# A change to a kernel

A Trainium2 kernel in raw Bass for eight cores. Each change is traced through the code before it is run; then its result is given, and at the end why.

## The inputs

From the reference program:

~~~python
D_MODEL = 2048
BATCH = 8
SEQ = 2048
DEPTH = 2
N_A_LAYERS = DEPTH // 2
N_B_LAYERS = DEPTH - N_A_LAYERS
NH_A = 8
DK_A = D_MODEL // 2 // NH_A
DV_A = D_MODEL // NH_A
QK_A = NH_A * DK_A
V_A = NH_A * DV_A
CONV_A = 4
CHUNK = 64
A_IN_COLS = 2 * QK_A + 3 * V_A + 2 * NH_A
NH_B = 16
DH_B = 128
W_B = NH_B * DH_B
QBLOCK = 128
ALPHA = (2.0 * DEPTH) ** 0.25
BETA = (8.0 * DEPTH) ** -0.25
LN_EPS = 1e-5
kernel_name = "yoco_mlstm_stickbreaking_hybrid"
def setup_inputs(seed: int = 0) -> dict:
    key = jax.random.key(seed)
    ks = jax.random.split(key, 16)
    f32 = jnp.float32
    nrm = lambda k, shape: jax.random.normal(k, shape, f32)
    x = nrm(ks[0], (BATCH, SEQ, D_MODEL))
    a_w_in = nrm(ks[1], (N_A_LAYERS, D_MODEL, A_IN_COLS)) * D_MODEL ** -0.5
    i_bias = 0.1 * nrm(ks[2], (N_A_LAYERS, NH_A))
    f_bias = jnp.linspace(3.0, 6.0, NH_A, dtype=f32)[None, :] + 0.1 * nrm(ks[3], (N_A_LAYERS, NH_A))
    a_gate_b = jnp.concatenate([i_bias, f_bias], axis=-1)
    a_conv_w = nrm(ks[4], (N_A_LAYERS, CONV_A, 2 * QK_A)) * CONV_A ** -0.5
    a_conv_b = 0.01 * nrm(ks[5], (N_A_LAYERS, 2 * QK_A))
    a_head_g = 1.0 + 0.02 * nrm(ks[6], (N_A_LAYERS, V_A))
    a_w_out = nrm(ks[7], (N_A_LAYERS, V_A, D_MODEL)) * (V_A ** -0.5) * BETA
    a_ln_g = 1.0 + 0.02 * nrm(ks[8], (N_A_LAYERS, D_MODEL))
    a_ln_b = 0.02 * nrm(ks[9], (N_A_LAYERS, D_MODEL))
    kv_w = nrm(ks[10], (D_MODEL, 2 * W_B)) * D_MODEL ** -0.5
    b_w_in = nrm(ks[11], (N_B_LAYERS, D_MODEL, 2 * W_B)) * D_MODEL ** -0.5
    b_w_out = nrm(ks[12], (N_B_LAYERS, W_B, D_MODEL)) * (W_B ** -0.5) * BETA
    b_ln_g = 1.0 + 0.02 * nrm(ks[13], (N_B_LAYERS, D_MODEL))
    b_ln_b = 0.02 * nrm(ks[14], (N_B_LAYERS, D_MODEL))
    return {"x": x, "a_w_in": a_w_in, "a_gate_b": a_gate_b, "a_conv_w": a_conv_w, "a_conv_b": a_conv_b,
            "a_head_g": a_head_g, "a_w_out": a_w_out, "a_ln_g": a_ln_g, "a_ln_b": a_ln_b,
            "kv_w": kv_w, "b_w_in": b_w_in, "b_w_out": b_w_out, "b_ln_g": b_ln_g, "b_ln_b": b_ln_b}
~~~

## The kernel

This version passes the check below. Parts that the changes do not touch are left out, as marked.

~~~python
import contextlib
import math
import numpy as np
import concourse.bass as bass
import concourse.mybir as mybir
from concourse.bass_utils import run_bass_kernel_spmd
F32 = mybir.dt.float32
BF16 = mybir.dt.bfloat16
AF = mybir.ActivationFunctionType
ALU = mybir.AluOpType
AX = mybir.AxisListType
S = 2048
D = 2048
KC = 16
NT = 16
# ... lines 16 to 22 left out
K = 1024
SCALE = 128.0 ** -0.5
STRETCH = [(0, (0,)), (1, (1, 0)), (2, (2, 1)), (2, (0,)), (3, (3, 2)), (3, (1, 0))]
NST = NH_B * 6 * 4
ATJ = [0, 4, 12, 0, 4, 12]
# ... lines 28 to 42 left out
class Plan:
    def __init__(self):
        self.ev = []
        self.qk = []
# ... lines 47 to 56 left out
        self.gbank, self.vbank, self.slot, self.slotof = [], [], {}, {}
        self.busy, self.ring, self.slots = {}, 0, 19
        self.build()
    def e(self, *a):
        self.ev.append(a)
# ... lines 62 to 64 left out
    def bank(self):
        self.ring += 1
        return (self.ring - 1) % 7
    def qk_block(self, h, w, tb, first=False):
# ... lines 69 to 81 left out
    def flush_silu(self):
        while self.pend:
            j = self.pend.pop(0)
            self.sil.append(j)
            self.e("silu", j)
    def abreast(self, gens):
        for _ in range(4):
            for g in gens:
                next(g)
    def g_tile(self, m, first=False):
        self.gbank.append(self.bank() if first else (1, 7)[m % 2])
        for c in range(0, KC, 4):
# ... lines 94 to 110 stand in the diff
        for m in range(NT, NN):
            if m % NT == 0:
                self.e("hgs", m // NT)
            yield from self.g_tile(m)
            yield from self.v_tile(m)
# ... lines 116 to 180 left out
        for _ in range(2 if X == "B" and t == NT - 1 else 1):
# ... lines 182 to 185 left out
    def ldx(self, X, t):
# ... lines 187 to 190 left out
        for hf in range(2):
            xq = o["xq"] if X == "A" else o["q"]
            slot = f"{X}x{t % 3}{hf}{xq}"
# ... lines 194 to 206 left out
        for _ in range(n):
# ... lines 208 to 266 left out
        for _ in range(n):
# ... lines 268 to 271 left out
    def build(self):
        e = self.e
        self.out = {X: dict(banks=[1, 2, 3, 7] if X == "A" else [4, 5, 6], ev=None, fin=[], defer=False, loaded=-1,
# ... lines 275 to 279 left out
        heads = [(h, w) for h in range(2) for w in range(2)]
        e("ldhg", 0)
        e("ldhg", 1)
# ... lines 283 to 293 stand in the diff
                        pass
                    if x:
# ... lines 296 to 303 stand in the diff
            if tb == 3:
                self.pieces += [("ldqk", h, w, p) for h in (2, 3) for w in range(2) for p in range(2)]
            tiles = range(4 * tb, 4 * tb + 4)
            if tb == 0:
                self.abreast([self.g_tile(m, True) for m in tiles])
                gens = [self.v_tile(m, True) for m in tiles]
                for _ in range(2):
                    for g in gens:
                        next(g)
            else:
# ... lines 314 to 323 stand in the diff
        qks, gvs = self.qk_stream(), self.gv_stream()
        ktr = 0
        woa = {0: (14, 30), 1: (4, 92)}
        for i in range(2):
            e("ktr", i)
        e("sc", 0)
# ... lines 330 to 400 left out
    def cross(self):
# ... lines 402 to 405 left out
        mm = lambda cols: cols / 2400 + 0.0025
        head = sum(cost(n) for n in range(24))
        own = sum(2 * mm(w) for n in range(24) for _, _, w in lane(n)[5])
# ... lines 409 to 489 left out
cst pools constants are written
iv vectors constants are written
u ACT copies of q/k blocks, three each and two in the last token block
# ... lines 493 to 499 stand in the diff
g PE has an o/z tile in its bank
ge ACT has the tanh and silu of an o/z tile
gt DVE has an o/z tile's product
vp PE has a v tile in its bank
ve ACT has a v tile in VX
gm POOL has an o/z tile's product times the head norm's scale
hg POOL has halved the scale of a head's norm
sc PE has a chunk's scores
stm DVE has a chunk's weighted scores
kp ACT has a chunk's weighted keys
num PE has a chunk's numerators
st PE has a chunk's state update
c32 DVE has the new state
cb ACT has the new state in bf16
# ... lines 514 to 516 left out
pj PE has a cross projection block in its bank
# ... lines 518 to 541 left out
        self.eng, self.sem, self.seen = eng, sem, {}
    def wait_ge(self, name, v):
        if v > self.seen.get(name, 0):
            self.seen[name] = v
            self.eng.wait_ge(self.sem(name), v)
def build():
    nc = bass.Bass("TRN2", target_bir_lowering=False)
    dt_in = lambda name, shape: nc.dram_tensor(name, shape, F32, kind="ExternalInput").ap()
    x_in = dt_in("x", [S, D])
    xT_in = dt_in("xT", [4, 128, KC, 512])
    a_qk = dt_in("a_qk", [16, 128, KC, 128])
    a_qk0 = dt_in("a_qk0", [4, 128, 4, 512])
# ... lines 554 to 560 stand in the diff
    a_ln_g = dt_in("a_ln_g", [1, D])
    a_ln_b = dt_in("a_ln_b", [1, D])
    b_wp = dt_in("b_wp", [64, 128, KC, 128])
    b_wo = dt_in("b_wo", [4, 128, KC, 512])
    b_ln_g = dt_in("b_ln_g", [1, D])
    b_ln_b = dt_in("b_ln_b", [1, D])
    y_out = nc.dram_tensor("y", [S, D], F32, kind="ExternalOutput").ap()
    mid_a = nc.dram_tensor("mid_a", [NT, 128, KC, 128], BF16).ap()
    mid_b = nc.dram_tensor("mid_b", [8, 128, KC, 256], BF16).ap()
    plan = Plan()
    with contextlib.ExitStack() as es:
        M = es.enter_context(nc.sbuf_tensor("M", [128, 207 * 512], BF16))
        PS = [es.enter_context(nc.psum_tensor(f"PS{i}", [128, 512], F32)) for i in range(8)]
        sems = {}
        def sem(name):
            if name not in sems:
                sems[name] = es.enter_context(nc.semaphore("s_" + name))
            return sems[name]
# ... lines 579 to 585 left out
        class Bump:
            def __init__(self, lo, hi):
                self.p, self.hi = lo, hi
            def __call__(self, cols, dt=BF16):
                lo = self.p
                self.p += (cols * (2 if dt == BF16 else 4) + 31) // 32 * 32
                assert self.p <= self.hi, (self.p, self.hi)
                return mv(lo, cols, dt)
        def w16(lo, cols):
            return mv(lo, KC * cols).rearrange("p (c n) -> p c n", c=KC)
        al = Bump(205 * K + 640, 207 * K)
# ... lines 597 to 600 left out
        LS = [al(4, F32) for i in range(2)]
# ... lines 602 to 606 left out
        XTv = mv(0, 4 * KC * 512).rearrange("p (b c j) -> p b c j", b=4, c=KC)
        WAG = [w16((64 + 24 * i) * K, 512) for i in range(2)]
        WAV = [w16((80 + 24 * i) * K, 256) for i in range(2)]
        WQK = [w16((112 + 4 * i) * K, 128) for i in range(4)]
        QT = mv(160 * K, 8 * 512).rearrange("p (b j) -> p b j", b=8)
        KT = mv(168 * K, 8 * 512).rearrange("p (b j) -> p b j", b=8)
        al = Bump(176 * K, 205 * K + 640)
        UB = [al(515, F32) for i in range(2)]
        ACC = [al(512, F32) for i in range(2)]
        VX = [al(VW) for i in range(4)] + [mv(160 * K - 1600 * (i + 1), VW) for i in range(15)]
# ... lines 617 to 624 left out
        CB = al(VW)
        STM = [al(128) for i in range(2)]
        KP = [al(128) for i in range(2)]
        WW = al(128, F32)
        FL = al(128, F32)
# ... lines 630 to 641 stand in the diff
        TMP = al(128, F32)
        SMX = al(2, F32)
        ROW = al(512, F32)[0:1, :].rearrange("p (a b) -> p a b", a=4)
# ... lines 645 to 648 left out
        WOA = [w16(lo * K, 512) for lo in (128, 144, 64, 112)]
        MIDL = [w16((80 + 4 * i) * K, 128) for i in range(2)]
        WR = [w16(lo, 128) for lo in (168 * K, 172 * K, 192 * K + 512, 196 * K + 512)]
        kb = lambda x: mv(x * K, 512)
# ... lines 653 to 657 left out
        AT = mv(85 * K, 20 * 512).rearrange("p (j q) -> p j q", j=20)
# ... lines 659 to 661 left out
        al = Bump(200 * K + 512, 205 * K + 640)
# ... lines 663 to 665 left out
        A = [mv((105 + 2 * i) * K, 1024) for i in range(4)] + [al(1024)]
        al = Bump(176 * K, 192 * K + 512)
# ... lines 668 to 696 left out
        def tensor():
            pe, P_ = Engine(nc.tensor, sem), nc.tensor
            held = {}
            def take(bank, kind, x):
                was, y = held.get(bank, (None, 0))
                held[bank] = (kind, x)
                if was == "qk":
                    pe.wait_ge("u", ucum[y + 1])
                elif was == "ca":
                    pe.wait_ge("ca", y)
                elif was == "g":
# ... lines 708 to 713 stand in the diff
                    pe.wait_ge("oa", 6 * y + 5)
                elif was == "st":
                    pe.wait_ge("c32", sts(y))
# ... lines 717 to 727 left out
            def xt_in(tb, c):
                pe.wait_ge(f"d_xt{c // 4 % 2}" if tb == 0 else f"d_xt{c // 8}", 16 * (c // 8 + 1) if tb == 0 else 32 + 16 * tb)
            def qk(j, lo, hi):
                h, w, tb = plan.qk[j]
                s = (2 * h + w) % 4
                bank = plan.qkbank[j]
                if lo == 0:
                    take(bank, "qk", j)
                    if h >= 2:
                        pe.wait_ge(f"d_wqk{s}", 32 * (h // 2))
                for c in range(lo, hi):
                    xt_in(tb, c)
                    if h < 2:
                        pe.wait_ge(f"d_wq0{c // 4 % 2}", 16 * (c // 8 + 1))
                    mm = P_.matmul(PS[bank][:, :], lhsT=WQK[s][:, c, :], rhs=XTv[:, tb, c, :],
# ... lines 743 to 771 stand in the diff
            def g(m, lo, hi):
                h, t = m // NT, m % NT
                bank = plan.gbank[m]
                if lo == 0:
                    take(bank, "g", m)
                    if h:
                        pe.wait_ge(f"d_wag{h % 2}", 128 * ((h + 1) // 2))
                for c in range(lo, hi):
                    if h == 0:
                        pe.wait_ge(f"d_g0{c // 4 % 2}", 16 * (c // 8 + 1))
                    mm = P_.matmul(PS[bank][:, :], lhsT=XTv[:, t // 4, c, (t % 4) * 128:(t % 4 + 1) * 128],
                                   rhs=WAG[h % 2][:, c, :], start=(c == 0), stop=(c == KC - 1))
                if hi == KC:
                    mm.then_inc(sem("g"), 1)
            def v(m, lo, hi):
                h, t = m // NT, m % NT
                bank = plan.vbank[m]
                if lo == 0:
                    take(bank, "v", m)
                    if h:
# ... lines 792 to 800 stand in the diff
                h, t, b, sl, col = blk(n)
                take(0, "sc", n)
                for w in range(2):
                    pe.wait_ge("silu", silord[plan.qkord[h, w, t // 4]] + 1)
                P_.matmul(PS[0][:, 0:128], lhsT=KT[:, b, sl], rhs=QT[:, b, sl], start=True, stop=True).then_inc(sem("sc"), 1)
            def st(n):
# ... lines 807 to 812 left out
                mm = P_.matmul(PS[nb][:, 0:257], lhsT=STM[n % 2], rhs=VX[plan.slot[n]], start=True, stop=(t == 0))
                if t > 0:
                    pe.wait_ge("cb", sts(n - 1))
                    mm = P_.matmul(PS[nb][:, 0:257], lhsT=QT[:, b, sl], rhs=CB, start=False, stop=True)
                mm.then_inc(sem("num"), 1)
                if t < NT - 1:
                    take(6, "st", n)
                    pe.wait_ge("kp", n + 1)
                    P_.matmul(PS[6][:, 0:257], lhsT=KP[n % 2], rhs=VX[plan.slot[n]], start=True, stop=True).then_inc(sem("st"), 1)
            def om(X, q, lo, hi):
                t, nb = q // 4, q % 4
                bank = plan.ombank[X][q]
# ... lines 825 to 832 left out
                for c in range(lo, hi):
# ... lines 834 to 843 left out
                    mm = P_.matmul(PS[bank][:, :], lhsT=lhsT, rhs=rhs, start=(c == 0), stop=(c == KC - 1))
                if hi == KC:
                    mm.then_inc(sem(X + "om"), 1)
            def pj(j, lo, hi):
                h, kind, tb = plan.pj[j]
                u = 4 * h + "KQVZ".index(kind)
                bank = plan.pjbank[j]
# ... lines 851 to 855 left out
                for c in range(lo, hi):
                    mm = P_.matmul(PS[bank][:, :], lhsT=WR[u % 4][:, c, :], rhs=XTv[:, tb, c, :],
                                   start=(c == 0), stop=(c == KC - 1))
                if hi == KC:
                    mm.then_inc(sem("pj"), 1)
            def fz(n):
                h, _, gq, i, diag, parts, w = lane(n)
                pe.wait_ge("pk", kqvs[pjord[h, "Q", gq]])
                for p, (b, lo, wp) in enumerate(parts):
                    f = FZ0[n] + p
                    take(f % 3, "fz", f)
                    pe.wait_ge("pk", kqvs[pjord[h, "K", b]])
                    P_.matmul(PS[f % 3][:, 0:wp], lhsT=QTb[gq][h % 2][:, i * 128:(i + 1) * 128],
                              rhs=KTb[b][h % 2][:, 0:wp], start=True, stop=True).then_inc(sem("zf"), 1)
            def av(g, p):
                h, s, gq, _, diag, parts, _ = lane(4 * g + 3)
                z, b = 4 * h + gq, parts[p][0]
                bank = (3, 7)[z % 2]
                first, own = p == 0 and s != 3 and s != 5, diag and p == len(parts) - 1
                if first:
                    take(bank, "mix", z)
# ... lines 877 to 879 left out
                for j in range(4):
                    f0 = j * 128 if own else 0
                    mm = P_.matmul(PS[bank][:, f0:512], lhsT=VVb[b][h % 2][:, j, :], rhs=AT[:, ATJ[s] + 4 * p + j, f0:512],
# ... lines 883 to 889 stand in the diff
                    own[name](*a)
        def scalar():
            ac, A_ = Engine(nc.scalar, sem), nc.scalar
            def qkx(j):
                h, w, tb = plan.qk[j]
                bank, u, hl = plan.qkbank[j], j % 2, (2 * h + w) % 4
                ac.wait_ge("acc", 4 * (j - 1))
                if tb == 0:
                    ac.wait_ge("iv", 5)
                    A_.copy(out=UB[u][:, 0:3], in_=Z3[:, 0:3]).then_inc(sem("u"), 1)
                else:
                    ac.wait_ge("u", ucum[plan.qkord[h, w, tb - 1] + 1])
                    A_.copy(out=UB[u][:, 0:3], in_=HALO[:, hl, :]).then_inc(sem("u"), 1)
                ac.wait_ge("qk", j + 1)
                A_.copy(out=UB[u][:, 3:515], in_=PS[bank][:, :]).then_inc(sem("u"), 1)
                if tb < 3:
                    ac.wait_ge("u", ucum[j] + 1)
                    A_.copy(out=HALO[:, hl, :], in_=PS[bank][:, 509:512]).then_inc(sem("u"), 1)
            def silu(j):
                h, w, tb = plan.qk[j]
                b = (4 * h + tb) % 8
                ac.wait_ge("acc", 4 * (j + 1))
                if h >= 2:
# ... lines 913 to 926 stand in the diff
                p, x = m % 2, plan.slot[m]
                ac.wait_ge("g", m + 1)
                ac.wait_ge("gt", m - 1)
                ac.wait_ge("oa", 6 * before(m) + 6)
                A_.activation(out=GT[x], in_=PS[plan.gbank[m]][:, 0:256], func=AF.Tanh, scale=0.5)
                A_.activation(out=GZ[p], in_=PS[plan.gbank[m]][:, 256:512], func=AF.Silu).then_inc(sem("ge"), 1)
            def vx(m):
                x, y = plan.slot[m], before(m)
                ac.wait_ge("vp", m + 1)
                if y >= 0 and y % NT < NT - 1:
                    ac.wait_ge("st", sts(y))
                elif y >= 0:
                    ac.wait_ge("num", y + 1)
                A_.copy(out=VX[x][:, 0:256], in_=PS[plan.vbank[m]][:, 0:256]).then_inc(sem("ve"), 1)
            def kp(n):
# ... lines 942 to 944 left out
                ac.wait_ge("ca", 3)
                if n >= 2:
                    ac.wait_ge("st", sts(n - 2))
                A_.activation(out=KP[n % 2], in_=KN[i % 2][:, n % 4, :], func=AF.Copy, scale=WW[:, col:col + 1]).then_inc(sem("kp"), 1)
            def st(n):
                h, t, b, sl, col = blk(n)
                if t < NT - 1:
                    ac.wait_ge("c32", sts(n))
                    ac.wait_ge("num", n + 1)
                    ac.wait_ge("ca", 5)
                    A_.activation(out=CB, in_=C32, func=AF.Copy, scale=DB[:, col + 8:col + 9]).then_inc(sem("cb"), 1)
            def ob(n):
# ... lines 957 to 959 left out
                A_.activation(out=MK[n % 3], in_=HB[p], func=AF.Copy, scale=SS[p][:, 2:3]).then_inc(sem("mk"), 1)
            def norm(X, t):
# ... lines 962 to 965 left out
                for hf in range(2):
                    seg = SCR[X][t % 3][hf]
                    A_.activation(out=seg, in_=seg, func=AF.Identity, bias=LS[p][:, 3:4],
                                  scale=LS[p][:, 1:2]).then_inc(sem(X + "xn"), 1)
            def fin(X, t, hf):
                if X == "A":
                    ac.wait_ge("Afin", 2 * (2 * t + hf) + 2)
                    ac.wait_ge(f"d_x1t{t % 2}", 16 * (t // 2))
                    if t == 0:
                        ac.wait_ge("vp", NN)
                    A_.copy(out=XB[t % 2][:, hf * 1024:(hf + 1) * 1024], in_=SCR[X][t % 3][hf]).then_inc(sem("Axb"), 1)
            def px(j):
                h, kind, tb = plan.pj[j]
                bank = plan.pjbank[j]
# ... lines 980 to 993 left out
                elif kind == "K":
                    ac.wait_ge("zf", 40 * (h - 1))
                    A_.copy(out=KTb[tb][h % 2], in_=PS[bank][:, :]).then_inc(sem("pk"), 1)
                else:
                    ac.wait_ge("zf", 40 * (h - 1) + (4, 12, 24, 0)[tb])
                    A_.copy(out=QTb[tb][h % 2], in_=PS[bank][:, :]).then_inc(sem("pk"), 1)
            def fz(n):
                parts, w = lane(n)[5:]
                for p, (b, lo, wp) in enumerate(parts):
# ... lines 1003 to 1005 left out
                    A_.activation(out=U[n % 2][:, 1024 - w + lo:1024 - w + lo + wp], in_=PS[f % 3][:, 0:wp], func=AF.Sigmoid,
                                  scale=-SCALE).then_inc(sem("us"), 1)
            def car(n):
                s, gq, i = lane(n)[1:4]
                w = lane(n)[6]
                if s in (2, 4):
                    ac.wait_ge("sn", n + 1)
                    A_.copy(out=CAR[gq - 2][:, i:i + 1], in_=P[n % 2][:, 1024 - w:1025 - w]).then_inc(sem("car"), 1)
            def crossinit():
                ac.wait_ge("ci", 3)
            own = dict(qkx=qkx, silu=silu, gate1=gate1, gate5=gate5, gx=gx, vx=vx, kp=kp, st=st, ob=ob, norm=norm,
# ... lines 1017 to 1020 left out
        def vector():
# ... lines 1022 to 1032 left out
            def qkx(j):
                h, w, tb = plan.qk[j]
                u, ch = j % 2, 8 * w + h
                wk = lambda k: PRT[:, k * 16 + ch:k * 16 + ch + 1]
                ve.wait_ge("d_par", 32)
                ve.wait_ge("u", ucum[j + 1])
                if j >= 2:
                    ve.wait_ge("silu", silord[j - 2] + 1)
                V.tensor_scalar(out=ACC[u], in0=UB[u][:, 3:515], scalar1=wk(3), scalar2=PRT[:, 64 + ch:65 + ch],
                                op0=ALU.mult, op1=ALU.add).then_inc(sem("acc"), 1)
                for x, k in enumerate((2, 1, 0)):
# ... lines 1044 to 1062 stand in the diff
            def gate4():
                ve.wait_ge("cp", 4)
                ve.wait_ge("iv", 4)
# ... lines 1066 to 1078 stand in the diff
                ve.wait_ge("ca", 2)
                V.tensor_tensor(out=TMP, in0=AA, in1=PS[7][:, 0:128], op=ALU.subtract).then_inc(sem("cv"), 1)
                V.tensor_tensor(out=BP, in0=BP, in1=PS[7][:, 0:128], op=ALU.subtract).then_inc(sem("cv"), 1)
                ve.wait_ge("ca", 4)
                V.tensor_scalar(out=FL, in0=FL, scalar1=1e18, scalar2=None, op0=ALU.min).then_inc(sem("cv"), 1)
            def gx(m):
                p, x = m % 2, plan.slot[m]
                ve.wait_ge("ge", m + 1)
                V.scalar_tensor_tensor(out=GT[x], in0=GT[x], scalar=1.0, in1=GZ[p],
                                       op0=ALU.add, op1=ALU.mult).then_inc(sem("gt"), 1)
            def sc(n):
                h, t, b, sl, col = blk(n)
                ve.wait_ge("sc", n + 1)
                ve.wait_ge("ca", 3)
# ... lines 1093 to 1095 left out
            def st(n):
# ... lines 1097 to 1099 left out
                ve.wait_ge("st", sts(n))
# ... lines 1101 to 1103 left out
                else:
                    ve.wait_ge("ca", 5)
                    ve.wait_ge("c32", sts(n) - 1)
                    V.scalar_tensor_tensor(out=C32, in0=C32, scalar=DB[:, col:col + 1], in1=PS[6][:, 0:257],
                                           op0=ALU.mult, op1=ALU.add).then_inc(sem("c32"), 1)
            def oa(n):
                h, t, b, sl, col = blk(n)
                p, nb = n % 2, 4 + n % 2
# ... lines 1112 to 1118 stand in the diff
                V.tensor_scalar(out=ss(0), in0=PS[nb][:, 256:257], scalar1=ss(4), scalar2=RT_EPS,
                                op0=ALU.max, op1=ALU.mult).then_inc(sem("oa"), 1)
                V.bn_aggr(out=BMV[p], in_=BST[p]).then_inc(sem("oa"), 1)
# ... lines 1122 to 1124 left out
                V.scalar_tensor_tensor(out=HB[p], in0=PS[nb][:, 0:256], scalar=BMV[p][:, 0:1], in1=GT[plan.slot[n]],
                                       op0=ALU.subtract, op1=ALU.mult).then_inc(sem("oa"), 1)
                V.scalar_tensor_tensor(out=ss(1), in0=ss(0), scalar=ss(0), in1=BMV[p][:, 1:2],
                                       op0=ALU.mult, op1=ALU.add).then_inc(sem("oa"), 1)
            def ev(X, q):
# ... lines 1130 to 1132 left out
                _, slot, v = plan.xld[X][t, nb // 2]
                ve.wait_ge("d_" + slot, v)
                V.scalar_tensor_tensor(out=seg, in0=seg, scalar=ALPHA, in1=PS[plan.ombank[X][q]][:, :],
                                       op0=ALU.mult, op1=ALU.add).then_inc(sem(X + "ev"), 1)
                ve.wait_ge(X + "ev", 2 * q + 1)
                V.bn_stats(out=STATS[t % 2][:, nb * 6:(nb + 1) * 6], in_=seg).then_inc(sem(X + "ev"), 1)
            def norm(X, t):
# ... lines 1140 to 1146 left out
                V.tensor_scalar(out=ls(0), in0=MV[p][:, 1:2], scalar1=LN_EPS, scalar2=None, op0=ALU.add).then_inc(sem(X + "nm"), 1)
            def fin(X, t, hf):
# ... lines 1149 to 1151 left out
                if X == "B" and t == NT - 1:
# ... lines 1153 to 1157 left out
                    for k in range(2):
                        ks, kb = slice(512 * k, 512 * k + 512), slice(hf * 1024 + 512 * k, hf * 1024 + 512 * k + 512)
                        V.scalar_tensor_tensor(out=seg[:, ks], in0=seg[:, ks], scalar=LS[t % 2][:, 1:2], in1=LNB[X][:, kb],
                                               op0=ALU.mult, op1=ALU.add).then_inc(sem("Bfin"), 1)
# ... lines 1162 to 1166 left out
                V.tensor_tensor(out=seg, in0=seg, in1=LNB[X][:, hs], op=ALU.add).then_inc(sem(X + "fin"), 1)
            def crossinit():
                for q in range(NT):
                    for hf in range(2):
                        _, slot, v = plan.yst["A"][q, hf]
                        ve.wait_ge("d_" + slot, v)
# ... lines 1173 to 1206 left out
            def mix(z):
# ... lines 1208 to 1212 left out
                    dst = MID0[:, :, h, :]
                else:
                    dst = MS[z % 3]
# ... lines 1216 to 1222 stand in the diff
                    own[name](*a)
        def load_x(q, X, t):
            for hf in range(2):
                _, slot, v = plan.xld[X][t, hf]
                if t >= 3:
                    _, yslot, yv = plan.yst[X][t - 3, hf]
# ... lines 1229 to 1231 left out
                if X == "B":
# ... lines 1233 to 1238 left out
                    _, yslot, yv = plan.yst["A"][t, hf]
# ... lines 1240 to 1242 left out
                elif t <= 2:
# ... lines 1244 to 1247 left out
                    q.wait_ge("st", sts(NN - 1))
                q.eng.dma_start(out=SCR[X][t % 3][hf], in_=(x_in if X == "A" else y_out)[t * 128:(t + 1) * 128, hf * 1024:(hf + 1) * 1024]).then_inc(sem("d_" + slot), 16)
        def store_y(q, X, t, hf):
            _, slot, v = plan.yst[X][t, hf]
            if X == "B" and t == NT - 1:
                for k in range(2):
                    q.wait_ge("Bfin", 4 * t + 3 * hf + 2 + k)
                    lo = hf * 1024 + 512 * k
                    q.eng.dma_start(out=y_out[t * 128:(t + 1) * 128, lo:lo + 512], in_=SCR[X][t % 3][hf][:, 512 * k:512 * k + 512]).then_inc(sem("d_" + slot), 16)
                return
            q.wait_ge(X + "fin", 2 * (2 * t + hf) + 2)
            if X == "B":
                _, xslot, xv = plan.xld["B"][t, hf]
                q.wait_ge("d_" + xslot, xv)
            q.eng.dma_start(out=y_out[t * 128:(t + 1) * 128, hf * 1024:(hf + 1) * 1024], in_=SCR[X][t % 3][hf]).then_inc(sem("d_" + slot), 16)
        def gpsimd():
            po, G = Engine(nc.gpsimd, sem), nc.gpsimd
            G.memset(ONE32, 1.0).then_inc(sem("cst"), 1)
# ... lines 1266 to 1270 left out
            def ldqk(h, w, p):
                s, c = (2 * h + w) % 4, slice(8 * p, 8 * p + 8)
                po.wait_ge("qk", plan.qkord[h - 2, w, 3] + 1)
                G.dma_start(out=WQK[s][:, c, :], in_=a_qk[8 * w + h][:, c, :]).then_inc(sem(f"d_wqk{s}"), 16)
            def ldxt(tb, x, c, n):
                G.dma_start(out=XTv[:, tb, c:c + n, :], in_=xT_in[tb][:, c:c + n, :]).then_inc(sem(f"d_xt{x % 2}"), 16)
            def ldg(h, p):
                if p < 8:
                    if h >= 2:
                        po.wait_ge("g", NT * (h - 1))
                    c = slice(2 * p, 2 * p + 2)
                    G.dma_start(out=WAG[h % 2][:, c, :], in_=a_g[h][:, c, :]).then_inc(sem(f"d_wag{h % 2}"), 16)
# ... lines 1283 to 1288 stand in the diff
            for c in range(4):
                if c >= 2:
                    po.wait_ge(f"d_xt{c % 2}", 16)
                ldxt(0, c, 4 * c, 4)
# ... lines 1293 to 1299 stand in the diff
                else:
                    po.wait_ge(f"d_g0{c % 2}", 16)
# ... lines 1302 to 1308 stand in the diff
                        po.wait_ge(f"d_v0{x}", 16)
                    else:
                        po.wait_ge(f"d_xt{x}", 16 + 16 * tb)
# ... lines 1312 to 1315 left out
            def hgs(h):
                po.wait_ge(f"d_hg{h % 2}", 16 * (h // 2 + 1))
                G.tensor_scalar(out=HGR[h % 2], in0=HGR[h % 2], scalar1=0.5, scalar2=None, op0=ALU.mult).then_inc(sem("hg"), 1)
            def gx(m):
                h, x = m // NT, plan.slot[m]
                po.wait_ge("gt", m + 1)
                po.wait_ge("hg", h + 1)
                G.tensor_tensor(out=GT[x], in0=GT[x], in1=HGR[h % 2], op=ALU.mult).then_inc(sem("gm"), 1)
            def oa(n):
                p = n % 2
                po.wait_ge("iv", 3)
                po.wait_ge("oa", 6 * n + 6)
# ... lines 1328 to 1336 stand in the diff
                    po.wait_ge("st", sts(n))
                elif nb == 3:
                    po.wait_ge("qk", 64)
# ... lines 1340 to 1342 left out
                G.dma_start(out=WOA[nb][:, c, :], in_=a_wo[nb][:, c, :]).then_inc(sem(f"d_woa{nb}"), 16)
            def norm(X, t):
                p = t % 2
                po.wait_ge(X + "nm", 2 * t + 2)
                G.tensor_tensor(out=LS[p][:, 1:2], in0=LS[p][:, 0:1], in1=NH, op=ALU.pow).then_inc(sem(X + "nrs"), 1)
                po.wait_ge(X + "nrs", 2 * t + 1)
                G.tensor_tensor(out=LS[p][:, 3:4], in0=LS[p][:, 2:3], in1=LS[p][:, 1:2], op=ALU.mult).then_inc(sem(X + "nrs"), 1)
            def ldwr(u, p):
# ... lines 1351 to 1362 left out
                G.dma_start(out=WR[u % 4][:, c, :], in_=b_wp[u][:, c, :]).then_inc(sem(f"d_wr{u % 4}"), 16)
            def gate(z, after):
                po.wait_ge("sg", z + 1)
                po.wait_ge("sb", after)
                G.tensor_tensor(out=SZ[z % NSZ], in0=SZ[z % NSZ], in1=ZC, op=ALU.mult).then_inc(sem("sz"), 1)
            def ldwob(i, p):
                nb, q = i // 4, i % 4
                if i < 11:
                    po.wait_ge("ci", 3)
                    po.wait_ge("Aom", 64)
                    G.dma_start(out=WOB[i][:, p, :], in_=b_wo[nb][:, q * 4 + p, :]).then_inc(sem("d_wob0"), 16)
                else:
                    po.wait_ge("pj", pjord[(NH_B - 1, "Z", 1) if i == 15 else (NH_B - 1, "KQVZ"[i - 11], 3)] + 1)
                    G.dma_start(out=WOB[i][:, p, :], in_=b_wo[nb][:, q * 4 + p, :]).then_inc(sem(f"d_wob{nb}"), 16)
# ... lines 1377 to 1380 left out
            def ldlnb(p):
                po.wait_ge("pj", len(plan.pj))
                hs = slice(1024 * (p % 2), 1024 * (p % 2) + 1024)
                G.dma_start(out=(LNG, LNB)[p // 2]["B"][:, hs], in_=(b_ln_g, b_ln_b)[p // 2][:, hs].partition_broadcast(128)).then_inc(sem("d_Bln"), 16)
# ... lines 1385 to 1409 left out
            own = dict(hgs=hgs, gx=gx, oa=oa, ldg=ldg, ldqk=ldqk, ldwoa=ldwoa, norm=norm, ldwr=ldwr, gate=gate, ldwob=ldwob, preload=preload, ldlnb=ldlnb,
# ... lines 1411 to 1414 left out
        def sync():
            sp, Q = Engine(nc.sync, sem), nc.sync
            Q.dma_start(out=PRT, in_=a_par).then_inc(sem("d_par"), 16)
            Q.dma_start(out=GB, in_=a_gate_b.partition_broadcast(128)).then_inc(sem("d_par"), 16)
# ... lines 1419 to 1469 left out
            own = dict(ldhg=ldhg, ktr=ktr, mt=mt, oc=oc, ldx=ldx, ldln=ldln, fin=fin, xt=xt, vt=vt, sb=sb, store=store)
# ... lines 1471 to 1473 left out
            for X in "AB":
                for t in range(NT):
                    for hf in range(2):
                        _, slot, v = plan.yst[X][t, hf]
                        sp.wait_ge("d_" + slot, v)
# ... lines 1479 to 1489 left out
def _tiles(w, n):
    k, cols = w.shape
    return np.ascontiguousarray(w.reshape(KC, 128, cols // n, n).transpose(2, 1, 0, 3))
def kernel(**inputs):
    f = lambda k: np.asarray(inputs[k], dtype=np.float32)
    x = f("x")
    wi = f("a_w_in")[0]
    og = wi[:, 4096:6144].reshape(D, NH_A, 1, 256)
    zg = wi[:, 6144:8192].reshape(D, NH_A, 1, 256)
    kv = f("kv_w")
    bw = f("b_w_in")[0]
    bp = np.stack([kv[:, 0:2048].reshape(D, NH_B, 128), bw[:, 0:2048].reshape(D, NH_B, 128),
                   kv[:, 2048:4096].reshape(D, NH_B, 128), bw[:, 2048:4096].reshape(D, NH_B, 128)], axis=2)
    cw = f("a_conv_w")[0].reshape(4, 16, 128)
    par = np.concatenate([cw.reshape(64, 128), f("a_conv_b").reshape(16, 128)], axis=0)
    qk = _tiles(wi[:, 0:2048], 128)
    w = {
        "a_qk": qk,
        "a_qk0": np.ascontiguousarray(qk[[0, 8, 1, 9]].reshape(4, 128, 4, 512).transpose(2, 1, 0, 3)),
# ... lines 1509 to 1515 stand in the diff
        "a_ln_g": f("a_ln_g").reshape(1, -1),
        "a_ln_b": f("a_ln_b").reshape(1, -1),
        "b_wp": _tiles(bp.reshape(D, 8192), 128),
        "b_wo": _tiles(f("b_w_out")[0], 512),
# ... lines 1520 to 1524 left out
    for i in range(8):
        xt = np.ascontiguousarray(x[i].reshape(4, 512, KC, 128).transpose(0, 3, 2, 1))
        maps.append(dict(w, x=np.ascontiguousarray(x[i]), xT=xt))
    res = run_bass_kernel_spmd(nc, maps, core_ids=list(range(8)))
    return np.stack([r["y"] for r in res.results], axis=0)
~~~

## The check

Each version is built for the chip and then run in the instruction-level simulator with its race detector on. The run must end, and the outputs must be finite and agree with the reference within bounds. A version can fail by a data race, a semaphore race, a deadlock, NaN or inf, wrong values, a read of memory that it has not written, or a refusal by the build. The simulator fills memory that was never written with NaN and refuses most reads of bytes that still belong to an earlier tile.

## Change 1, to the kernel above

~~~diff
--- before.py
+++ after.py
@@ -94,17 +94,21 @@
             self.e("g", m, c, c + 4)
             if c + 4 < KC:
                 yield None
-        self.slot[m] = x = min(y for y in range(self.slots) if y not in self.busy)
-        self.busy[x] = m
-        self.slotof.setdefault(x, []).append(m)
+        self.take_slot(m)
         self.e("gx", m)
         yield None
+    def take_slot(self, m):
+        if m not in self.slot:
+            self.slot[m] = x = min(y for y in range(self.slots) if y not in self.busy)
+            self.busy[x] = m
+            self.slotof.setdefault(x, []).append(m)
     def v_tile(self, m, first=False):
         self.vbank.append(self.bank() if first else 2)
         for c in range(0, KC, 8):
             self.e("v", m, c, c + 8)
             if c + 8 < KC:
                 yield None
+        self.take_slot(m)
         self.e("vx", m)
         yield None
     def gv_stream(self):
@@ -283,11 +287,12 @@
         for tb in range(4):
             if tb < 2:
                 self.abreast([self.qk_block(h, w, tb, True) for h, w in heads])
-                e("gif", tb)
                 self.flush_silu()
             else:
-                e("gif", tb)
                 if tb == 3:
+                    for m in range(12, 16):
+                        for _ in self.v_tile(m, True):
+                            pass
                     e("gate1")
                 for x, (h, w) in enumerate(heads):
                     for _ in self.qk_block(h, w, tb, True):
@@ -296,8 +301,8 @@
                         was = self.pend.pop(0)
                         self.sil.append(was)
                         e("silu", was)
-                    if tb == 3 and x:
-                        e(("gate2", "gate3", "gate4")[x - 1])
+                    if tb == 3 and x % 2:
+                        e(("gate2", "gate3")[x // 2])
                 self.flush_silu()
             if tb == 0:
                 e("hgs", 0)
@@ -314,10 +319,11 @@
                 for m in tiles:
                     for _ in self.g_tile(m, True):
                         pass
-                    if m == 13:
-                        e("gate5")
-                    for _ in self.v_tile(m, True):
-                        pass
+                    if m in (12, 14):
+                        e(("gate4", "gate5")[m // 2 - 6])
+                    if tb < 3:
+                        for _ in self.v_tile(m, True):
+                            pass
         for _ in range(4):
             self.drip()
         self.pieces += [("ldg", 2, p) for p in range(12)]
@@ -493,7 +499,7 @@
 qk PE has a q/k block in its bank
 acc DVE convolution steps of q/k blocks, four each
 silu ACT has a q/k block in QT or KT
-gif PE has the gate logits of a token block
+gi DVE has a token tile's gate logits
 cv DVE steps of the gate chain
 ca ACT steps of the gate chain
 cp PE steps of the gate chain
@@ -554,7 +560,7 @@
     a_hg = dt_in("a_hg", [1, D])
     a_g = dt_in("a_g", [NH_A, 128, KC, 512])
     a_v = dt_in("a_v", [NH_A, 128, KC, 256])
-    a_gi = dt_in("a_gi", [128, KC, 16])
+    a_v0 = dt_in("a_v0", [128, KC, 272])
     a_par = dt_in("a_par", [128, 80])
     a_gate_b = dt_in("a_gate_b", [1, 16])
     a_wo = dt_in("a_wo", [4, 128, KC, 512])
@@ -630,12 +636,12 @@
         DB = al(128, F32)
         PRT = al(80, F32)
         Z3 = al(4, F32)
-        al = Bump(128 * K, 160 * K - 15 * 1600)
-        WGI = al(KC * 16).rearrange("p (c n) -> p c n", c=KC)
+        V0 = Bump(128 * K, 160 * K - 15 * 1600)(KC * 272).rearrange("p (c n) -> p c n", c=KC)
+        al = Bump(80 * K, 88 * K)
         ID32 = al(128, F32)
         ONE32 = al(128, F32)
         GB = al(16, F32)
-        GI = al(128, F32)
+        GI = al(256, F32).rearrange("p (t g) -> p t g", g=16)
         SPF = al(128, F32)
         BP = al(128, F32)
         AA = al(128, F32)
@@ -708,6 +714,8 @@
                     pe.wait_ge("ge", y + 1)
                 elif was == "v":
                     pe.wait_ge("ve", y + 1)
+                    if y < NT:
+                        pe.wait_ge("gi", y + 1)
                 elif was == "sc":
                     pe.wait_ge("stm", y + 1)
                 elif was == "num":
@@ -743,29 +751,19 @@
                                    start=(c == 0), stop=(c == KC - 1))
                 if hi == KC:
                     mm.then_inc(sem("qk"), 1)
-            def gif(tb):
-                pe.wait_ge("d_wgi", 16)
-                for t in range(4 * tb, 4 * tb + 4):
-                    for c in range(KC):
-                        xt_in(tb, c)
-                        mm = P_.matmul(PS[7][:, t * 16:(t + 1) * 16],
-                                       lhsT=XTv[:, tb, c, (t % 4) * 128:(t % 4 + 1) * 128],
-                                       rhs=WGI[:, c, :], start=(c == 0), stop=(c == KC - 1))
-                mm.then_inc(sem("gif"), 1)
             def gate2():
                 pe.wait_ge("cst", 3)
-                pe.wait_ge("cv", 2)
                 pe.wait_ge("ca", 2)
                 P_.matmul(PS[7][:, 0:128], lhsT=MASKC, rhs=SPF, start=True, stop=True).then_inc(sem("cp"), 1)
             def gate3():
-                pe.wait_ge("cv", 4)
+                pe.wait_ge("cv", 2)
                 P_.matmul(PS[7][0:1, 128:256], lhsT=ONE32[:, 0:1], rhs=SPF, start=True, stop=True).then_inc(sem("cp"), 1)
                 P_.transpose(out=PS[7][:, 256:384], in_=AA, identity=ID32).then_inc(sem("cp"), 1)
             def gate4():
-                pe.wait_ge("cv", 5)
+                pe.wait_ge("cv", 3)
                 P_.matmul(PS[7][0:1, 384:512], lhsT=SMX[:, 0:1], rhs=ID32, start=True, stop=True).then_inc(sem("cp"), 1)
             def gate5():
-                pe.wait_ge("cv", 11)
+                pe.wait_ge("cv", 9)
                 P_.matmul(PS[7][:, 0:128], lhsT=ONE32[0:1, :], rhs=ROW[:, 2, :], start=True, stop=True).then_inc(sem("cp"), 1)
                 P_.matmul(PS[7][:, 128:256], lhsT=ONE32[0:1, :], rhs=ROW[:, 3, :], start=True, stop=True).then_inc(sem("cp"), 1)
                 held[7] = ("ca", 5)
@@ -792,9 +790,10 @@
                         pe.wait_ge(f"d_wav{h % 2}", 64 * ((h + 1) // 2))
                 for c in range(lo, hi):
                     if h == 0:
+                        xt_in(t // 4, c)
                         pe.wait_ge(f"d_v0{c // 8}", 16)
-                    mm = P_.matmul(PS[bank][:, 0:256], lhsT=XTv[:, t // 4, c, (t % 4) * 128:(t % 4 + 1) * 128],
-                                   rhs=WAV[h % 2][:, c, :], start=(c == 0), stop=(c == KC - 1))
+                    mm = P_.matmul(PS[bank][:, 0:256 if h else 272], lhsT=XTv[:, t // 4, c, (t % 4) * 128:(t % 4 + 1) * 128],
+                                   rhs=WAV[h % 2][:, c, :] if h else V0[:, c, :], start=(c == 0), stop=(c == KC - 1))
                 if hi == KC:
                     mm.then_inc(sem("vp"), 1)
             def sc(n):
@@ -883,7 +882,7 @@
                                    start=(first and j == 0), stop=(s in (0, 1, 3, 5) and p == len(parts) - 1 and j == 3),
                                    skip_group_check=True)
                 mm.then_inc(sem("av"), 1)
-            own = dict(qk=qk, gif=gif, gate2=gate2, gate3=gate3, gate4=gate4, gate5=gate5, g=g, v=v, sc=sc,
+            own = dict(qk=qk, gate2=gate2, gate3=gate3, gate4=gate4, gate5=gate5, g=g, v=v, sc=sc,
                        st=st, om=om, pj=pj, fz=fz, av=av)
             for name, *a in plan.ev:
                 if name in own:
@@ -913,14 +912,14 @@
                     ac.wait_ge("num", NT * (h - 2) + 4 * tb + 4)
                 A_.activation(out=(QT, KT)[w][:, b, :], in_=ACC[j % 2], func=AF.Silu).then_inc(sem("silu"), 1)
             def gate1():
-                ac.wait_ge("cv", 1)
-                A_.activation(out=TMP, in_=SPF, func=AF.Exp, scale=-1.0).then_inc(sem("ca"), 1)
+                ac.wait_ge("gi", NT)
+                A_.activation(out=TMP.rearrange("p (t h) -> p t h", h=8), in_=GI[:, :, 8:16], func=AF.Exp, scale=-1.0).then_inc(sem("ca"), 1)
                 ac.wait_ge("ca", 1)
                 A_.activation(out=SPF, in_=TMP, func=AF.Ln, bias=1.0, scale=1.0).then_inc(sem("ca"), 1)
             def gate5():
-                ac.wait_ge("cv", 12)
+                ac.wait_ge("cv", 10)
                 A_.activation(out=WW, in_=TMP, func=AF.Exp, bias=-0.5 * math.log(128.0), scale=1.0).then_inc(sem("ca"), 1)
-                ac.wait_ge("cv", 13)
+                ac.wait_ge("cv", 11)
                 A_.activation(out=FL, in_=BP, func=AF.Exp).then_inc(sem("ca"), 1)
                 A_.activation(out=DB, in_=PS[7][:, 128:256], func=AF.Exp).then_inc(sem("ca"), 1)
             def gx(m):
@@ -1044,19 +1043,17 @@
                     ve.wait_ge("acc", 4 * j + 1 + x)
                     V.scalar_tensor_tensor(out=ACC[u], in0=UB[u][:, k:k + 512], scalar=wk(k), in1=ACC[u],
                                            op0=ALU.mult, op1=ALU.add).then_inc(sem("acc"), 1)
-            def gate1():
-                g3 = PS[7][:, 0:256].rearrange("p (t g) -> p t g", g=16)
-                ve.wait_ge("gif", 4)
-                ve.wait_ge("d_par", 32)
-                V.tensor_tensor(out=SPF.rearrange("p (t h) -> p t h", h=8), in0=g3[:, :, 8:16],
-                                in1=GB[:, 8:16].unsqueeze(1).broadcast_to([128, NT, 8]), op=ALU.add).then_inc(sem("cv"), 1)
-                V.tensor_tensor(out=GI.rearrange("p (t h) -> p t h", h=8), in0=g3[:, :, 0:8],
-                                in1=GB[:, 0:8].unsqueeze(1).broadcast_to([128, NT, 8]), op=ALU.add).then_inc(sem("cv"), 1)
+            def vx(m):
+                if m < NT:
+                    ve.wait_ge("ve", m + 1)
+                    ve.wait_ge("d_par", 32)
+                    V.tensor_tensor(out=GI[:, m, :], in0=PS[plan.vbank[m]][:, 256:272], in1=GB, op=ALU.add).then_inc(sem("gi"), 1)
             def gate2():
                 ve.wait_ge("cp", 1)
                 V.tensor_copy(out=BP, in_=PS[7][:, 0:128]).then_inc(sem("cv"), 1)
-                ve.wait_ge("cv", 3)
-                V.tensor_tensor(out=AA, in0=GI, in1=BP, op=ALU.add).then_inc(sem("cv"), 1)
+                ve.wait_ge("cv", 1)
+                t3 = lambda ap: ap.rearrange("p (t h) -> p t h", h=8)
+                V.tensor_tensor(out=t3(AA), in0=GI[:, :, 0:8], in1=t3(BP), op=ALU.add).then_inc(sem("cv"), 1)
             def gate3():
                 ve.wait_ge("cp", 3)
                 V.tensor_reduce(out=SMX[:, 0:1], in_=PS[7][:, 256:384], axis=AX.X, op=ALU.max).then_inc(sem("cv"), 1)
@@ -1066,13 +1063,13 @@
                 V.tensor_copy(out=hv(SD1)[:, :, 1:17], in_=th(PS[7][0:1, 384:512])).then_inc(sem("cv"), 1)
                 V.tensor_scalar(out=hv(SD0)[:, :, 2:17], in0=th(PS[7][0:1, 128:256])[:, :, 0:15],
                                 scalar1=-1.0, scalar2=None, op0=ALU.mult).then_inc(sem("cv"), 1)
-                ve.wait_ge("cv", 7)
+                ve.wait_ge("cv", 5)
                 V.tensor_tensor_scan(out=SR2, data0=SD0, data1=SD1, initial=0.0, op0=ALU.add, op1=ALU.max).then_inc(sem("cv"), 1)
-                ve.wait_ge("cv", 8)
+                ve.wait_ge("cv", 6)
                 V.tensor_copy(out=th(ROW[:, 2, :]), in_=hv(SR2)[:, :, 1:17]).then_inc(sem("cv"), 1)
                 V.tensor_tensor(out=th(ROW[:, 3, :]), in0=hv(SR2)[:, :, 0:16], in1=hv(SD0)[:, :, 1:17],
                                 op=ALU.add).then_inc(sem("cv"), 1)
-                ve.wait_ge("cv", 10)
+                ve.wait_ge("cv", 8)
                 V.tensor_tensor(out=ROW[:, 3, :], in0=ROW[:, 3, :], in1=ROW[:, 2, :], op=ALU.subtract).then_inc(sem("cv"), 1)
             def gate5():
                 ve.wait_ge("cp", 6)
@@ -1112,7 +1109,7 @@
                 ss = lambda i: SS[p][:, i:i + 1]
                 ve.wait_ge("num", n + 1)
                 V.bn_stats(out=BST[p], in_=PS[nb][:, 0:256]).then_inc(sem("oa"), 1)
-                ve.wait_ge("cv", 14)
+                ve.wait_ge("cv", 12)
                 V.tensor_scalar(out=ss(4), in0=PS[nb][:, 256:257], scalar1=-1.0, scalar2=FL[:, col:col + 1],
                                 op0=ALU.mult, op1=ALU.max).then_inc(sem("oa"), 1)
                 ve.wait_ge("oa", 6 * n + 2)
@@ -1216,7 +1213,7 @@
                     ve.wait_ge(f"d_ms{z % 3}", 16 * ms_before(z))
                 two = (lambda ap: ap.rearrange("p (b n) -> p b n", b=2)) if z == 60 else (lambda ap: ap)
                 V.tensor_tensor(out=dst, in0=two(PS[(3, 7)[z % 2]][:, :]), in1=two(SZ[z % NSZ][:, :]), op=ALU.mult).then_inc(sem("mx"), 1)
-            own = dict(qkx=qkx, gate1=gate1, gate2=gate2, gate3=gate3, gate4=gate4, gate5=gate5, gx=gx, sc=sc, st=st,
+            own = dict(qkx=qkx, vx=vx, gate2=gate2, gate3=gate3, gate4=gate4, gate5=gate5, gx=gx, sc=sc, st=st,
                        oa=oa, ev=ev, norm=norm, fin=fin, crossinit=crossinit, sn=sn, sb=sb, mix=mix)
             for name, *a in plan.ev:
                 if name in own:
@@ -1283,6 +1280,10 @@
                 else:
                     if h >= 2:
                         po.wait_ge("vp", NT * (h - 1))
+                    if h == 2:
+                        po.wait_ge("cv", 12)
+                        po.wait_ge("ca", 5)
+                        po.wait_ge("cp", 6)
                     c = slice(4 * p - 32, 4 * p - 28)
                     G.dma_start(out=WAV[h % 2][:, c, :], in_=a_v[h][:, c, :]).then_inc(sem(f"d_wav{h % 2}"), 16)
             WQ0 = mv(112 * K, 4 * KC * 128).rearrange("p (s n) -> p s n", s=4)
@@ -1293,7 +1294,6 @@
                 if c >= 2:
                     po.wait_ge(f"d_wq0{c % 2}", 16)
                 G.dma_start(out=WQ0[:, :, 512 * c:512 * (c + 1)], in_=a_qk0[c]).then_inc(sem(f"d_wq0{c % 2}"), 16)
-            G.dma_start(out=WGI, in_=a_gi).then_inc(sem("d_wgi"), 16)
             for c in range(4):
                 if c < 2:
                     po.wait_ge(f"d_xt{c}", 32)
@@ -1302,7 +1302,7 @@
                 G.dma_start(out=WAG[0][:, 4 * c:4 * c + 4, :], in_=a_g[0][:, 4 * c:4 * c + 4, :]).then_inc(sem(f"d_g0{c % 2}"), 16)
             for c in range(2):
                 po.wait_ge(f"d_g0{c}", 32)
-                G.dma_start(out=WAV[0][:, 8 * c:8 * c + 8, :], in_=a_v[0][:, 8 * c:8 * c + 8, :]).then_inc(sem(f"d_v0{c}"), 16)
+                G.dma_start(out=V0[:, 8 * c:8 * c + 8, :], in_=a_v0[:, 8 * c:8 * c + 8, :]).then_inc(sem(f"d_v0{c}"), 16)
             for tb in range(1, 4):
                 for x in range(2):
                     if tb == 1:
@@ -1328,9 +1328,7 @@
                 G.tensor_tensor(out=SS[p][:, 2:3], in0=SS[p][:, 1:2], in1=NH, op=ALU.pow).then_inc(sem("rs"), 1)
             def ldwoa(nb, n, p):
                 if nb == 0:
-                    po.wait_ge("cv", 14)
-                    po.wait_ge("ca", 5)
-                    po.wait_ge("cp", 6)
+                    po.wait_ge("vp", NT)
                 if nb < 2:
                     po.wait_ge("oa", 6 * n + 6)
                     po.wait_ge("num", n + 1)
@@ -1509,7 +1507,7 @@
         "a_hg": f("a_head_g").reshape(1, -1),
         "a_g": _tiles(np.concatenate([og, zg], axis=2).reshape(D, 4096), 512),
         "a_v": _tiles(wi[:, 2048:4096], 256),
-        "a_gi": _tiles(wi[:, 8192:8208], 16)[0],
+        "a_v0": _tiles(np.concatenate([wi[:, 2048:2304], wi[:, 8192:8208]], axis=1), 272)[0],
         "a_par": np.ascontiguousarray(par.T),
         "a_gate_b": f("a_gate_b").reshape(1, -1),
         "a_wo": _tiles(f("a_w_out")[0], 512),
~~~

### Trace

1. Hunks in order.
 - `take_slot(m)` is split out and called from `g_tile` and `v_tile`.
 - In the prologue `gif` goes, v tiles 12..15 move ahead of `gate1`, and gates 2..5 are respaced.
 - `gif` becomes semaphore `gi`, and input `a_gi` becomes `a_v0` [128,16,272].
 - `V0` sits at 128K. The gate scratch moves to 80K..88K, with `GI` now 256 fp32.
 - `take` gains a `gi` wait. PE gate waits are renumbered. PE `v` writes 272 columns for head 0.
 - ACT `gate1` and `gate5`, DVE `vx`, `gate2`, `gate4`, and `oa` with cv 12 are edited.
 - POOL's `ldg` for h == 2 takes the cv/ca/cp waits, the WGI load goes, V0 is loaded, and `ldwoa` 0 waits vp 16. The host builds `a_v0`.

2. Space for V0. 16*272*2 = 8704 bytes from 131072 ends at 139776. The limit is 163840-24000 = 139840, which is also the start of the lowest VX slot, so 64 bytes remain. WQK[3] ends at 128K. No overlap.

3. Space at 80K, limit 8192. ID32, ONE32, SPF, BP, AA and TMP take 6*512 = 3072. GB 64, GI 1024, SMX 32 and ROW 2048 bring it to 6240. SD0, SD1 and SR2 are allocated in left-out lines; `hv(...)[:, :, 1:17]` over eight heads implies 136 fp32 = 544 each, giving 7872. WGI took 512 and GI grew by 512, so the total matches the old one. On the printed evidence 320 bytes are free; the left-out lines are not visible in full.

4. Who else owns 80K..88K? WAG[0] is 64..80K, WAG[1] 88..104K, WAV[1] 104..112K. WAV[0] is 80..88K, but head 0 now reads `V0`, and the WAV[0] load of a_v[0] is replaced. The first WAV[0] write is `ldg(2, 8..11)`. It waits vp 16, cv 12, ca 5, cp 6. The last readers of the scratch are PE gate5 (ONE32, ROW: cp 6), ACT gate5 (TMP, BP: up to ca 5), and DVE gate5 (cv 12). GB was last read in `vx(15)`, behind gi 16, which ACT waited before ca 1. All covered. FL, WW, DB are allocated before this Bump. Then v with h=2 waits `d_wav0` 64, and four loads give 64.

5. cv recount. gate2: BP 1, AA 2. gate3: SMX 3. gate4: SD1 4, SD0 5, scan 6, ROW2 7, ROW3 8, subtract 9. gate5: TMP 10, BP 11, FL 12. The waits read: PE gate3 cv 2, PE gate4 cv 3, DVE scan 5, ROW copies 6, subtract 8, PE gate5 cv 9, ACT 10 and 11, `oa` 12. Each meets its producer. ca stays 2+3 = 5, cp 1+2+1+2 = 6.

6. The new DVE read. PE `v(m)` fills 272 columns of a bank (1088 bytes of 2048) and increments `vp`. ACT copies 0:256 and increments `ve`. DVE waits `ve` m+1, then reads 256:272. So could ACT and DVE meet in one bank, which the Trainium skill's PSUM page counts as a collision even for two reads? `ve.wait_ge("ve", m + 1)` orders them. Reuse by PE waits both `ve` y+1 and `gi` y+1 for y < 16. For y = 15 that is gi 16, the final count.

7. Same-engine dependence on DVE: GI is written in `vx`, and `gate2` reads GI[:, :, 0:8] with no gi wait printed there. The Vector page warns that a DVE read after write needs a semaphore. DVE waits cp 1; PE issued that matmul after ca 2; ACT `gate1` waited gi 16. The chain closes it. BP to AA waits cv 1.

8. Plan order. For tb 0 `g_tile` yields three times and then after gx, four nexts; `v_tile` takes two. `vbank` grows 0..11 in tb 0..2, then 12..15 before the tb 3 blocks; `gbank` grows in order too. v(12..15) takes slots 12..15 from 19, and `g_tile` later finds m in `self.slot` and skips. No duplicate enters `slotof`. `gx(12)` events come later with the same slot.

9. Deadlock. ACT gate1 needs gi 16: DVE vx(15) is earlier in the plan and needs ve 16, from ACT vx(15), also earlier. PE gate2 (after block x=1) needs ca 2, already planned. gate3 follows x=3, gate4 follows g(12), gate5 follows g(14); indices 12//2-6 = 0 and 14//2-6 = 1. POOL's `ldg(2, ...)` is queued after the loop, past gate5. These waits point backwards in the common order.

10. XT arrival. v(12..15) is now the first reader of token block 3: `xt_in(3, c)` was added and waits d_xt0/1 ≥ 80. For tb 0 the waits are 16 and 32 by c//8. Those loads have no dependence on later v tiles; V0's own loads wait d_g0 32 and then feed `d_v0` 16.

11. Bank 7. The ring is modulo 7, banks 0..6, so the gates have it alone. gate2 writes 0:128; DVE copies it by cv 1; gate3 writes after cv 2. DVE reduces by cv 3 before gate4 writes; DVE finishes reading by cv 5 before gate5 writes after cv 9. ACT reads DB columns after cv 11, when DVE's reads are over. `held[7] = ("ca", 5)` guards the next taker.

12. Values. Columns 8192:8208 follow v columns 2048:2304 of head 0 in `a_v0`; `_tiles(...,272)[0]` is [128,16,272]. GI[:, t, 8:16] is the forget logit, and exp(-x), ln(1+·) gives SPF, as before. `t3` views BP and AA as t*8+h, matching TMP's layout. Operands are fp32, PSUM is taken once per DVE operation. PE's V0 read is bf16 after the POOL casting load, legal for that queue.

13. WOA[0] at 128..144K overwrites V0. `ldwoa` nb 0 waits vp 16, the last V0 read, and the VX part keeps its `oa` and `num` waits. The old cv/ca/cp waits are needed no longer there, since the scratch has moved and step 4 covers it. `gif` and `d_wgi` have no printed user left.

14. No printed line yields a fault. The riskiest new access is DVE's read of columns 256:272 beside ACT's copy; it is closed by the `ve` wait and by PE's `gi` wait. Remaining doubt lies in left-out users of the scratch or of old cv counts. A pass is forecast.

Verdict before the run: it passes the check (chance of passing: 86 in 100).

### Result

The version passed the check. It also gave the right result on a Trainium2 chip.

## Why change 1 passed

A near version failed with a data race:

~~~text
PsumBankConflict: PSUM bank conflict (core 0): DVE READ(PS1) and the earlier Activation READ(PS1) both use PSUM bank 1, partitions 0-31, and nothing orders them: the earlier instruction is Activation instruction #25 and engine DVE is only synchronized with Activation instructions through #24.
Prior Instruction I-10635 : ACT TensorCopy out=[dt.bfloat16@M_set+94240:[[105984, 128], [1, 256]]] in=[dt.float32@PS1_set:[[512, 128], [1, 256]]]  update:S[s_ve]++1
Current Instruction I-3899 : DVE TensorTensor out=[dt.float32@M_set+20752:[[52992, 128], [1, 16]]] in=[dt.float32@PS1_set+256:[[512, 128], [1, 16]], dt.float32@M_set+20736:[[52992, 128], [1, 16]]] op=AluOpType.add  update:S[s_gi]++1
~~~

From that version to this one:

~~~diff
--- before.py
+++ after.py
@@ -1046,5 +1046,5 @@
             def vx(m):
                 if m < NT:
-                    ve.wait_ge("vp", m + 1)
+                    ve.wait_ge("ve", m + 1)
                     ve.wait_ge("d_par", 32)
                     V.tensor_tensor(out=GI[:, m, :], in0=PS[plan.vbank[m]][:, 256:272], in1=GB, op=ALU.add).then_inc(sem("gi"), 1)
~~~

The easiest place to break is the bank of a head 0 v tile, which now has two readers on two engines. PE fills 272 columns and increments `vp`. ACT's `vx` copies columns 0:256 into `VX`, and DVE's new `vx` reads columns 256:272 into `GI`. The Trainium skill's PSUM page says that two engines on one bank and quadrant collide, reads against reads and disjoint columns included.

`ve.wait_ge("ve", m + 1)` keeps this right, because `ve` rises when ACT's copy completes. The near version waited `vp` there. Both engines then depended only on PE, and the run reported exactly that pair: I-10635, ACT's copy of 256 columns of PS1 that updates `s_ve`, against I-3899, DVE's add at PS1+256 over 16 columns that updates `s_gi`. DVE was synchronized with ACT through #24 only, and the copy is #25.

The other side of the bank is its reuse by PE. There `take` waits `ve` y+1 and, for `y < NT`, also `gi` y+1, so no matmul writes the bank while either reader is on it. The bank rule comes from the skill page; the pair comes from the message.

The trace in hindsight. The forecast was right. Step 6 decided it: it asked whether ACT and DVE meet in one bank, closed that with the `ve` wait, and closed PE's reuse with `gi` y+1. The near version's message confirms both the hazard and the closing line.

Step 3 took 544 bytes each for `SD0`, `SD1` and `SR2` from slices, since their allocations are left out; the build's acceptance settles that the scratch fits. The message's addresses agree with the printed part: `GB` at 20736*4 = 82944 = 81920 + 1024, and `GI` 64 bytes on. The doubt in step 14 about left-out users of the scratch or of old `cv` counts is settled for this run by the pass.

To carry over. When a PSUM tile gains a second reader on another engine in the same bank and quadrant, check that one reader is ordered after the other's completion, directly or through a chain of waits or a barrier, and not only after PE's, even for disjoint columns, and that the bank's next writer is ordered after both readers, for example by waiting for both or for the reader that waited for the other.
